# A change to a kernel

A Trainium2 kernel in Tile. Each change is traced through the code before it is run; then its result is given, and at the end why.

## The inputs

From the reference program:

~~~python
D_MODEL = 2048
BATCH = 1
SEQ = 256
DEPTH = 1
S5_WIDTH = D_MODEL // 2
S5_GROUP = 16
S5_GROUPS = S5_WIDTH // S5_GROUP
S5_STATE = 64
S5_DT_MIN = 0.001
S5_DT_MAX = 0.1
DN_HEADS = 8
DN_DK = 128
DN_DV = 128
DN_QK_WIDTH = DN_HEADS * DN_DK
DN_V_WIDTH = DN_HEADS * DN_DV
DN_CONV = 4
DN_CHUNK = 64
DN_DT_MIN = 0.001
DN_DT_MAX = 0.1
FFN_DIM = 5632
FFN_CONV = 3
NORM_EPS = 1e-6
OFF_U = S5_WIDTH
OFF_QKV = OFF_U + 2 * DN_QK_WIDTH + DN_V_WIDTH
OFF_Z = OFF_QKV + DN_V_WIDTH
OFF_BETA = OFF_Z + DN_HEADS
OFF_ALPHA = OFF_BETA + DN_HEADS
OFF_GS = OFF_ALPHA + D_MODEL
N_IN = OFF_GS + D_MODEL
SPLITS = [OFF_U, OFF_QKV, OFF_Z, OFF_BETA, OFF_ALPHA, OFF_GS]
D_MIX = D_MODEL
D_POOL = D_MIX // 2
POOL_WINDOWS = (2, 4, 8, 16)
N_POOL_GROUPS = len(POOL_WINDOWS)
POOL_GROUP_DIM = D_POOL // N_POOL_GROUPS
D_GLA = D_MIX - D_POOL
GLA_HEADS = 4
GLA_DV = D_GLA // GLA_HEADS
GLA_DK_TOTAL = D_GLA // 2
GLA_DK = GLA_DK_TOTAL // GLA_HEADS
GLA_GATE_RANK = 16
CHUNK = 64
D_FF = 5632
def setup_inputs(seed=0):
    out = dict(first_inputs(seed))
    for name, value in second_inputs(seed + 1).items():
        if name != "x":
            out[name + "_2"] = value
    return out
def setup_inputs(seed=0):
    import zlib
    import numpy as np
    out = dict(_drawn_inputs(seed))
    spreads = {}
    factors = {'mix_norm_w': 3.553,
     's5_log_dt': 32.184,
     's5_a_re': 64.0,
     's5_a_im': 32.008,
     's5_b_re': 44.0,
     's5_b_im': 46.04,
     's5_c_re': 44.688,
     's5_c_im': 45.016,
     'dn_norm_w': 7.213,
     'ffn_norm_w': 3.218,
     'ffn1_norm_2': 3.116,
     'b_alpha_2': 8.0,
     'gla_norm_2': 22.491,
     'ffn2_norm_2': 8.0,
     'final_norm_2': 8.491,
     'pool_scale_2': 3.169}
    for name, (base, spread) in spreads.items():
        noise = np.random.default_rng([zlib.crc32(name.encode()), seed]).standard_normal(out[name].shape)
        drawn = base * np.exp(spread * noise) if base else spread * noise
        out[name] = __import__('jax').numpy.asarray(drawn.astype(out[name].dtype))
    for name, factor in factors.items():
        out[name] = (out[name] * factor).astype(out[name].dtype)
    return out
~~~

## The kernel

This version passes the check below. Parts that the changes do not touch are left out, as marked.

~~~python
import math
from contextlib import ExitStack
import numpy as np
import concourse.bass as bass
import concourse.tile as tile
from concourse import mybir
from concourse._compat import with_exitstack
F32 = mybir.dt.float32
F32R = mybir.dt.float32r
I32 = mybir.dt.int32
AF = mybir.ActivationFunctionType
ALU = mybir.AluOpType
PSUM = bass.MemoryType.PSUM
P = 128
T = 256
D = 2048
KT = D // P
EPS = 1e-6
HEADS = 8
FT = 44
NS = 32
PC = {}
# ... lines 23 to 31 left out
NPC = _n
CC = {}
# ... lines 34 to 37 left out
NCC = _n
NC1 = P
@with_exitstack
def tile_kernel(ctx: ExitStack, tc: tile.TileContext, A, out, cfg=None):
# ... lines 42 to 45 left out
    const = ctx.enter_context(tc.tile_pool(name="const", bufs=1))
    wp = ctx.enter_context(tc.tile_pool(name="wp", bufs=3))
    hp = ctx.enter_context(tc.tile_pool(name="hp", bufs=2))
    xp = ctx.enter_context(tc.tile_pool(name="xp", bufs=1))
    ev = ctx.enter_context(tc.tile_pool(name="ev", bufs=2))
    pg = ctx.enter_context(tc.tile_pool(name="pg", bufs=4, space=PSUM))
    px = ctx.enter_context(tc.tile_pool(name="px", bufs=4, space=PSUM))
    def bank():
        return px.tile([P, 512], F32, tag="side", name="side")
    def v3(ap, b):
        return ap.rearrange("p (a b) -> p a b", b=b)
    prm = const.tile([P, NPC], F32, name="prm")
    def quarter(q, name, keep=None):
        t = xp.tile([P, 4, T], F32, tag=f"x{q}", name=f"{name}{q}")
        if keep is not None:
            keep.append(t)
        return [t[:, i, :] for i in range(4)]
    def load_w(src, n=1024):
        raw = wp.tile([P, n], F32, tag="wr", bufs=cfg.get("wr", 4), name="wr")
        sp.dma_start(out=raw, in_=src)
        return raw
    x0, xq0 = [], []
    for q in range(4):
        t = xp.tile([P, 4, T], F32, tag=f"x{q}", name=f"x{q}")
# ... lines 70 to 75 left out
    def par(name, i=0, n=1):
        o, _ = PC[name]
        return prm[:, o + i : o + i + n]
    ones_mean = const.tile([P, P], F32, name="ones_mean")
    pool_e.memset(ones_mean, 1.0 / D)
    ones = const.tile([P, P], F32, name="ones")
    pool_e.memset(ones, 1.0)
    epst = const.tile([P, 2], F32, name="epst")
    pool_e.memset(epst[:, 0:1], EPS)
    pool_e.memset(epst[:, 1:2], EPS * EPS * P)
    warm = const.tile([P, 2], F32, name="warm")
    def warm_sqrt():
        act.activation(warm, epst, AF.Sqrt)
    warm_sqrt()
    ident = const.tile([P, P], F32, name="ident")
    sp.dma_start(out=ident, in_=A["ident"])
    def split_w(src, n=1024):
        raw = load_w(src, n)
        hi = wp.tile([P, n], F32R, tag="wh", bufs=cfg.get("wh", 3), name="wh")
        lo = wp.tile([P, n], F32R, tag="wl", bufs=cfg.get("wl", 3), name="wl")
        with tc.high_priority(offset=cfg.get("hpo", 600)):
            act.copy(out=hi, in_=raw)
            dve.tensor_tensor(out=lo, in0=raw, in1=hi.bitcast(F32), op=ALU.subtract)
        return hi, lo
    def split_x(dst, src):
        act.copy(out=dst[:, 0, :], in_=src)
        dve.tensor_tensor(out=dst[:, 1, :], in0=src, in1=dst[:, 0, :].bitcast(F32), op=ALU.subtract)
    def mm3(ps, wh, wl, xt, first, last):
        pe.matmul(ps, wl, xt[:, 0, :], start=first, stop=False)
        pe.matmul(ps, wh, xt[:, 1, :], start=False, stop=False)
        pe.matmul(ps, wh, xt[:, 0, :], start=False, stop=last)
    def gemm(srcs, xts):
        ps = pg.tile([P, T], F32, tag="pt", name="pt")
        n = len(xts)
        k = 0
        for s in srcs:
            hi, lo = split_w(s)
            h3, l3 = v3(hi, P), v3(lo, P)
            for j in range(8):
                mm3(ps, h3[:, j, :], l3[:, j, :], xts[k], k == 0, k == n - 1)
                k += 1
        return ps
    def gemm2(srcs, xts):
        ps = pg.tile([P, 2, T], F32, tag="pt", name="pt2")
# ... lines 120 to 130 left out
    def low_half(ps, scale=1.0):
        t = ev.tile([P, T], F32, tag="e0", bufs=3, name="lowh")
        act.activation(t, ps[:, 1, :], AF.Copy, scale=scale)
        return t
    def join(o, ps):
        add(o, ps[:, 0, :], low_half(ps))
    def gemm_f32(raws, xs):
        ps = pg.tile([P, T], F32, tag="pt", name="pt")
        for i, raw in enumerate(raws):
            r3 = v3(raw, P)
            for j in range(8):
                k = 8 * i + j
                pe.matmul(ps, r3[:, j, :], xs[k], start=k == 0, stop=k == len(xs) - 1)
        return ps
    def rsqrt(r, s, t):
        act.activation(r, s, AF.Sqrt)
        dve.reciprocal(out=r, in_=r)
        mul(t, s, r)
        mul(t, t, r)
        ts(t, t, -0.5, ALU.mult, 1.5, ALU.add)
        mul(r, r, t)
    def rstd_of(acc, pre=None, ps=None):
# ... lines 153 to 155 left out
        r = ev.tile([P, T], F32, tag="rstd", bufs=2, name="rstd")
        a = ev.tile([P, T], F32, tag="e0", bufs=3, name="ra")
        b = ev.tile([P, T], F32, tag="e1", bufs=3, name="rb")
# ... lines 159 to 166 left out
    def square(k, xk, acc):
        if k == 0:
            act.activation(acc, xk, AF.Square)
        else:
            sq = ev.tile([P, T], F32, tag="sq", name="sq")
            act.activation(sq, xk, AF.Square)
            dve.tensor_tensor(out=acc, in0=acc, in1=sq, op=ALU.add)
    def rstd_tok(acc, pre=None, sb=True):
# ... lines 175 to 177 left out
        c = ev2.tile([P, 4, 2], F32, tag="rc", bufs=2, name="rc")
# ... lines 179 to 189 left out
        rd = ev2.tile([P, 2, P], F32, tag="rdg", bufs=1, name="rdg")
# ... lines 191 to 196 left out
        b = ev.tile([P, T], F32, tag="rstd", bufs=2, name="rstd")
# ... lines 198 to 200 left out
        def __init__(self):
            self.acc = None
        def add(self, k, xk):
            if k == 0:
                self.acc = new_acc()
            square(k, xk, self.acc)
            if k == KT - 2:
                act.activation(warm, self.acc[:, 0:2], AF.Sqrt)
        def rstd(self):
            return rstd_tok(self.acc)[0]
    def norm_block(k, xk, gain):
        g = par(gain, k)
        h = hp.tile([P, 2, T], F32R, tag=f"h{k}", name=f"h{k}")
        act.activation(h[:, 0, :], xk, AF.Copy, scale=g)
        dve.scalar_tensor_tensor(out=h[:, 1, :], in0=xk, scalar=g, in1=h[:, 0, :].bitcast(F32),
                                 op0=ALU.mult, op1=ALU.subtract)
        return h
    def new_acc():
        return ev2.tile([P, T], F32, tag="acc", bufs=2, name="acc")
    def scratch(i, shape, name):
        return hp.tile(shape, F32, tag=f"h{8 + i}", name=name)
    lanes = [[], []]
    side = lanes[0]
    credit = [0.0]
    def pump(n):
        credit[0] += n
        while credit[0] >= 1.0:
            credit[0] -= 1.0
            for lane in lanes:
                while lane:
                    try:
                        next(lane[0])
                        break
                    except StopIteration:
                        lane.pop(0)
    def drain():
        while any(lanes):
            pump(1)
    def mul(o, a, b):
        dve.tensor_tensor(out=o, in0=a, in1=b, op=ALU.mult)
    def add(o, a, b):
        dve.tensor_tensor(out=o, in0=a, in1=b, op=ALU.add)
    def sub(o, a, b):
        dve.tensor_tensor(out=o, in0=a, in1=b, op=ALU.subtract)
    def ts(o, a, s1, op0, s2=None, op1=None):
        if op1 is None:
            dve.tensor_scalar(out=o, in0=a, scalar1=s1, scalar2=None, op0=op0)
        else:
            dve.tensor_scalar(out=o, in0=a, scalar1=s1, scalar2=s2, op0=op0, op1=op1)
    def stt(o, a, s, b, op0, op1):
        dve.scalar_tensor_tensor(out=o, in0=a, scalar=s, in1=b, op0=op0, op1=op1)
    MAGIC = 12582912.0
    def exp_acc(o, src, tmp):
        xx, kk, r, p = tmp(), tmp(), tmp(), tmp()
        ts(xx, src, 89.0, ALU.min, -104.0, ALU.max)
        ts(kk, xx, 1.4426950408889634, ALU.mult, MAGIC, ALU.add)
        ts(kk, kk, -MAGIC, ALU.add)
        stt(r, kk, -0.693359375, xx, ALU.mult, ALU.add)
        stt(r, kk, 2.12194440e-4, r, ALU.mult, ALU.add)
        ts(p, r, 1.0 / 5040.0, ALU.mult)
# ... lines 261 to 264 left out
        ts(r, r, -MAGIC, ALU.add)
        sub(kk, kk, r)
        i1 = tmp(I32)
        ts(i1, r, 127.0, ALU.add, 8388608.0, ALU.mult)
# ... lines 269 to 272 left out
    def log1p_exp_negabs(o, src, tmp):
        e, z, z2 = o, tmp(), tmp()
        act.activation(e, src, AF.Abs)
        act.activation(e, e, AF.Exp, scale=-1.0)
        ts(z, e, 2.0, ALU.add)
        dve.reciprocal(out=z, in_=z)
        mul(z, z, e)
        mul(z2, z, z)
        ts(o, z2, 2.0 / 17.0, ALU.mult)
        for k in range(7, 0, -1):
            stt(o, o, 2.0 / (2 * k + 1), z2, ALU.add, ALU.mult)
        stt(o, o, 2.0, z, ALU.add, ALU.mult)
    def wsrc(name, b, n=2):
        return [A[name][n * b + i] for i in range(n)]
    mctx = ExitStack()
    mp = mctx.enter_context(tc.tile_pool(name="mp", bufs=1))
    xg = [scratch(i, [P, 2, T], "xg") for i in range(8)]
    xg = [t[:, i, :] for t in xg for i in range(2)]
    ps = bank()
    for q in range(4):
        sq = [hp.tile([P, 2, T], F32, tag=f"h{2 * q + i}", name="sq0") for i in range(2)]
        for k in range(4 * q, 4 * q + 4):
            act.activation(xg[k], x0[k], AF.Copy, scale=par("mix_norm", k))
        act.activation(sq[0], xq0[q][:, 0:2, :], AF.Square)
        mul(sq[1], xq0[q][:, 2:4, :], xq0[q][:, 2:4, :])
        add(sq[1], sq[1], sq[0])
        add(sq[0][:, 0, :], sq[1][:, 0, :], sq[1][:, 1, :])
        pe.matmul(ps[:, :T], ones_mean, sq[0][:, 0, :], start=q == 0, stop=q == 3)
    u = mp.tile([P, 8, T], F32, tag="g0", name="u")
    nu = cfg.get("nu", 4)
    first = [gemm_f32(raw0 if b == 0 else [load_w(s) for s in wsrc("w_u", b)], xg) for b in range(nu)]
    r0 = rstd_of(None, ps=ps)
    for b in range(nu):
        mul(u[:, b, :], first[b], r0)
    hs = []
    for k in range(KT):
        h = hp.tile([P, 2, T], F32R, tag=f"h{k}", name=f"h{k}")
        stt(x0[k], x0[k], par("mix_norm", k), r0, ALU.mult, ALU.mult)
        split_x(h, x0[k])
        hs.append(h)
    def gemm_u():
        for b in range(nu, 8):
            ps = gemm(wsrc("w_u", b), hs)
            act.copy(out=u[:, b, :], in_=ps)
    ys = [None] * 8
    def put_ys(kt):
        y = hp.tile([P, 2, T], F32R, tag=f"h{kt if kt < 4 else kt + 4}", name=f"ys{kt}")
        split_x(y, u[:, kt, :])
        ys[kt] = y
    cst = mctx.enter_context(tc.tile_pool(name="cst", bufs=1))
    cs_t = [cst.tile([P, NC1], F32, name="cs_t")]
    sp.dma_start(out=cs_t[0], in_=A["cst"][:, :NC1])
    def con(name, i=0, n=P):
        o = CC[name][0] + i * P
        return cs_t[0][:, o : o + n] if o < NC1 else cs_t[1][:, o - NC1 : o - NC1 + n]
    ea = cst.tile([P, 8], F32, name="ea")
    s5ctx = ExitStack()
    sp_ = s5ctx.enter_context(tc.tile_pool(name="s5", bufs=2))
    def s5():
        cw = 40
        cnt = [0]
        pts = [scratch(i, [P, 512], "s5p") for i in range(4)]
        def tmp(dt=F32, w=NS):
            i = cnt[0]
            cnt[0] += 1
            t = pts[i // 12][:, cw * (i % 12) : cw * (i % 12) + w]
            return t if dt is F32 else t.bitcast(dt)
        lr, li = par("s5_re", 0, NS), par("s5_im", 0, NS)
        dts = tmp(w=40)
        ldt = tmp(w=40)
        dve.tensor_copy(out=ldt[:, :NS], in_=par("log_dt", 0, NS))
        dve.tensor_copy(out=ldt[:, NS:], in_=par("a_log", 0, 8))
        exp_acc(dts, ldt, lambda dt=F32: tmp(dt, 40))
        dve.tensor_copy(out=ea, in_=dts[:, NS:])
        dt = dts[:, :NS]
        mag = cst.tile([P, NS], F32, name="mag")
        z = tmp()
        mul(z, lr, dt)
        exp_acc(mag, z, tmp)
        yield
        th, n, r, q2, odd, r2, s, c = (tmp() for _ in range(8))
        mul(th, li, dt)
        ts(n, th, 2.0 / math.pi, ALU.mult, MAGIC, ALU.add)
        ts(n, n, -MAGIC, ALU.add)
        c1 = 1.5703125
        c2 = float(np.float32(np.round((math.pi / 2 - c1) * 2.0**22) / 2.0**22))
        c3 = math.pi / 2 - c1 - c2
        stt(r, n, -c1, th, ALU.mult, ALU.add)
        stt(r, n, -c2, r, ALU.mult, ALU.add)
        stt(r, n, -c3, r, ALU.mult, ALU.add)
        ts(q2, n, 0.25, ALU.mult, -0.375, ALU.add)
        ts(q2, q2, MAGIC, ALU.add)
        ts(q2, q2, -MAGIC, ALU.add)
        stt(n, q2, -4.0, n, ALU.mult, ALU.add)
        ts(q2, n, 1.5, ALU.is_ge)
        stt(odd, q2, -2.0, n, ALU.mult, ALU.add)
        mul(r2, r, r)
        ts(s, r2, 1.0 / 362880.0, ALU.mult)
        for k in (-1.0 / 5040.0, 1.0 / 120.0, -1.0 / 6.0):
            stt(s, s, k, r2, ALU.add, ALU.mult)
        stt(s, s, 1.0, r, ALU.add, ALU.mult)
        ts(c, r2, -1.0 / 3628800.0, ALU.mult)
        for k in (1.0 / 40320.0, -1.0 / 720.0, 1.0 / 24.0, -0.5):
            stt(c, c, k, r2, ALU.add, ALU.mult)
        ts(c, c, 1.0, ALU.add)
        ev_, so, co = tmp(), tmp(), tmp()
        ts(ev_, odd, -1.0, ALU.mult, 1.0, ALU.add)
        t1, t2 = tmp(), tmp()
        mul(t1, s, ev_)
        mul(t2, c, odd)
        add(so, t1, t2)
        mul(t1, c, ev_)
        mul(t2, s, odd)
        add(co, t1, t2)
        ts(q2, q2, -2.0, ALU.mult, 1.0, ALU.add)
        mul(so, so, q2)
        ts(odd, odd, -2.0, ALU.mult, 1.0, ALU.add)
        mul(q2, q2, odd)
        mul(co, co, q2)
        yield
        nr, ni, den, kr, ki = th, n, r, tmp(), tmp()
        mul(nr, mag, co)
        ts(nr, nr, -1.0, ALU.add)
        mul(ni, mag, so)
        mul(den, lr, lr)
        mul(t1, li, li)
        add(den, den, t1)
        dve.reciprocal(out=den, in_=den)
        mul(t1, nr, lr)
        mul(t2, ni, li)
        add(kr, t1, t2)
        mul(kr, kr, den)
        mul(t1, ni, lr)
        mul(t2, nr, li)
        sub(ki, t1, t2)
        mul(ki, ki, den)
        pw = cst.tile([P, 3, 8, NS], F32, name="pw")
        def unit(l, cc, ss):
            mul(t1, cc, cc)
            mul(t2, ss, ss)
            add(t1, t1, t2)
            ts(t1, t1, -0.5, ALU.mult, 1.5, ALU.add)
            mul(pw[:, 0, l, :], cc, t1)
            mul(pw[:, 1, l, :], ss, t1)
            ts(pw[:, 2, l, :], pw[:, 1, l, :], -1.0, ALU.mult)
        unit(0, co, so)
        for l in range(1, 8):
            a, b = pw[:, 0, l - 1, :], pw[:, 1, l - 1, :]
            mul(co, a, a)
            mul(so, b, b)
            sub(co, co, so)
            mul(so, a, b)
            ts(so, so, 2.0, ALU.mult)
            unit(l, co, so)
        yield
        cc_ = mp.tile([P, NS, 2, 32], F32, tag="z", name="cmat")
        sp.dma_start(out=cc_, in_=A["s5_c"])
        w = mp.tile([P, 2, NS, 32], F32, tag="g1", name="wsm")
        krb = kr.unsqueeze(2).to_broadcast([P, NS, 32])
        kib = ki.unsqueeze(2).to_broadcast([P, NS, 32])
        ta, tb = w[:, 0], w[:, 1]
        mul(ta, cc_[:, :, 0, :], kib)
        mul(tb, cc_[:, :, 1, :], krb)
        mul(cc_[:, :, 0, :], cc_[:, :, 0, :], krb)
        for i in range(2):
            t3 = scratch(4 + i, [P, 16, 32], "t3")
            ci = cc_[:, 16 * i : 16 * i + 16]
            mul(t3, ci[:, :, 1, :], kib[:, 16 * i : 16 * i + 16])
            sub(ci[:, :, 0, :], ci[:, :, 0, :], t3)
        stt(cc_[:, :, 1, :], ta, -1.0, tb, ALU.mult, ALU.subtract)
        yield
        wr, wi = w[:, 0], w[:, 1]
        dve.memset(wr[:, :, 0:1], 1.0)
        dve.memset(wi[:, :, 0:1], 0.0)
        for l in range(5):
            n_ = 1 << l
            cb = pw[:, 0, l, :].unsqueeze(2).to_broadcast([P, NS, n_])
            sb = pw[:, 1, l, :].unsqueeze(2).to_broadcast([P, NS, n_])
            ta, tb = (scratch(4 + i, [P, NS, 16], "t3")[:, :, :n_] for i in range(2))
            mul(ta, wr[:, :, :n_], cb)
            mul(tb, wi[:, :, :n_], sb)
            sub(wr[:, :, n_ : 2 * n_], ta, tb)
            mul(ta, wr[:, :, :n_], sb)
            mul(tb, wi[:, :, :n_], cb)
            add(wi[:, :, n_ : 2 * n_], ta, tb)
        yield
        for kt in range(8):
            xs = [scratch(j, [P, 2, T], "xs") for j in range(4)]
            for j in range(4):
                s_ = 4 * kt + j
                bm = sp_.tile([P, 2, P], F32, tag="bm", bufs=2, name="bm")
                sp.dma_start(out=bm, in_=A["s5_b"][s_])
                pb = bank()
                p2 = v3(pb, T)
                for c in range(2):
                    pe.matmul(p2[:, c, :], bm[:, c, :], u[:, kt, :], start=True, stop=True)
                wt = sp_.tile([P, 2, T], F32, tag="wt", name="wt")
                act.copy(out=wt[:, :, 0:32], in_=w[:, :, s_, :])
                for l in range(5, 8):
                    n_ = 1 << l
                    tm = sp_.tile([P, 2, P], F32, tag="tm", name="tm")
                    cc1, ss1, ns1 = (pw[:, i, l, s_ : s_ + 1] for i in range(3))
                    act.activation(tm[:, 0, :n_], wt[:, 0, :n_], AF.Copy, scale=cc1)
                    act.activation(tm[:, 1, :n_], wt[:, 0, :n_], AF.Copy, scale=ss1)
                    stt(wt[:, 0, n_ : 2 * n_], wt[:, 1, :n_], ns1, tm[:, 0, :n_], ALU.mult, ALU.add)
                    stt(wt[:, 1, n_ : 2 * n_], wt[:, 1, :n_], cc1, tm[:, 1, :n_], ALU.mult, ALU.add)
                yield
                wre = wt[:, 0, :].unsqueeze(1).to_broadcast([P, 2, T])
                wim = wt[:, 1, :].unsqueeze(1).to_broadcast([P, 2, T])
                t1 = scratch(4, [P, 2, T], "t1")
                t2 = scratch(5, [P, 2, T], "t2")
                mul(t1, p2, wre)
                mul(t2, p2, wim)
                add(t1[:, 0, :], t1[:, 0, :], t2[:, 1, :])
                sub(t1[:, 1, :], t1[:, 1, :], t2[:, 0, :])
                yield
                zz = scratch(6, [P, 2, T], "zz")
                mb = mag[:, s_ : s_ + 1].to_broadcast([P, T])
                for c in range(2):
                    dve.tensor_tensor_scan(out=zz[:, c, :], data0=mb, data1=t1[:, c, :], initial=0.0,
                                           op0=ALU.mult, op1=ALU.add)
                t1 = scratch(4, [P, 2, T], "t1")
                t2 = scratch(5, [P, 2, T], "t2")
                mul(t1, zz, wre)
                mul(t2, zz, wim)
                sub(xs[j][:, 0, :], t1[:, 0, :], t2[:, 1, :])
                add(xs[j][:, 1, :], t1[:, 1, :], t2[:, 0, :])
                yield
            yp = bank()
            for c in range(2):
                for j in range(4):
                    pe.matmul(yp[32 * j : 32 * j + 32, :T], cc_[:, 4 * kt + j, c, :], xs[j][:, c, :],
                              start=c == 0, stop=c == 1, tile_position=(0, 32 * j))
            y = u[:, kt, :]
            stt(y, y, par("s5_d", kt), yp[:, :T], ALU.mult, ALU.add)
            act.activation(y, y, AF.Gelu)
            if kt < 4:
                put_ys(kt)
            yield
    side.append(s5())
    pump(cfg.get("pre", 5))
    gemm_u()
    if stop == "s5":
        drain()
        o = ev.tile([P, 8, T], F32, tag="dbg", bufs=1, name="dbg")
        for k in range(8):
            add(o[:, k, :], ys[k][:, 0, :].bitcast(F32), ys[k][:, 1, :].bitcast(F32))
            sp.dma_start(out=out[k], in_=o[:, k, :])
        s5ctx.close()
        mctx.close()
        return
    cpool = [None]
    def conv(ps, rstd, taps, n, dst):
        e = ps
        if rstd is not None:
            e = cpool[0].tile([P, T], F32, tag="e3", bufs=2, name="ce")
            join(e, ps)
            mul(e, e, rstd)
        act.activation(dst, e, AF.Copy, scale=taps(n - 1))
        for i in range(1, n):
            stt(dst[:, i:], e[:, : T - i], taps(n - 1 - i), dst[:, i:], ALU.mult, ALU.add)
    rate, rate2 = cfg.get("rate", 2), cfg.get("rate2", 4)
    qk, vv = [], []
    for hd in range(HEADS):
        t = mp.tile([P, 2, T], F32, tag=f"qk{hd}", name=f"qk{hd}")
        v = mp.tile([P, T], F32, tag=f"v{hd}", name=f"v{hd}")
        for part, dst in ((0, t[:, 1, :]), (1, t[:, 0, :]), (2, v)):
            b = 3 * hd + part
            if b % cfg.get("nat", 100) == cfg.get("nat", 100) - 1:
                ps = gemm_f32([load_w(s) for s in wsrc("w_qkv", b)], x0)
            else:
                ps = gemm(wsrc("w_qkv", b), hs)
            act.copy(out=dst, in_=ps)
            pump(rate)
        qk.append(t)
        vv.append(v)
    raw = wp.tile([P, KT * 16], F32, tag="wr", bufs=cfg.get("wr", 4), name="wba")
    sp.dma_start(out=raw, in_=A["w_ba"])
    bh = wp.tile([P, KT * 16], F32R, tag="wh", bufs=cfg.get("wh", 3), name="wbah")
    bl = wp.tile([P, KT * 16], F32R, tag="wl", bufs=cfg.get("wl", 3), name="wbal")
    act.copy(out=bh, in_=raw)
    sub(bl, raw, bh.bitcast(F32))
    ps = pg.tile([P, T], F32, tag="pt", name="pt")
    for k in range(KT):
        mm3(ps[:16, :], v3(bh, 16)[:, k, :], v3(bl, 16)[:, k, :], hs[k], k == 0, k == KT - 1)
    ba = cst.tile([16, T], F32, name="ba")
    act.copy(out=ba, in_=ps[:16, :])
    beta = cst.tile([P, 2, 8], F32, name="beta")
    gc = cst.tile([P, 2, 8], F32, name="gc")
    ngc = cst.tile([P, 2, 8], F32, name="ngc")
    negc = cst.tile([P, 2, 8], F32, name="negc")
    etl = cst.tile([P, 8], F32, name="etl")
    def dn_gates():
        pt = bank()
        p3 = v3(pt[:, :32], 16)
        for t in range(2):
            pe.transpose(p3[:, t, :], ba[:, P * t : P * t + P], ident[:16, :16])
        sm = cst.tile([P, 6, 2, 8], F32, name="sm")
        act.activation(beta, p3[:, :, 0:8], AF.Sigmoid)
        xa, g = sm[:, 0], sm[:, 1]
        add(xa, p3[:, :, 8:16], par("dt_bias", 0, 8).unsqueeze(1).to_broadcast([P, 2, 8]))
        cnt = [2]
        def tmp():
            cnt[0] += 1
            return sm[:, cnt[0] - 1].rearrange("p a b -> p (a b)")
        x2, g2 = (a.rearrange("p a b -> p (a b)") for a in (xa, g))
        log1p_exp_negabs(g2, x2, tmp)
        stt(g2, x2, 0.0, g2, ALU.max, ALU.add)
        stt(g, g, -1.0, ea.unsqueeze(1).to_broadcast([P, 2, 8]), ALU.mult, ALU.mult)
        yield
        pc = bank()
        pe.matmul(pc[:, :16], con("utri"), g2, start=True, stop=True)
        pe.matmul(pc[:, 16:24], ones, g[:, 0, :], start=True, stop=True)
        f = lambda a: a.rearrange("p a b -> p (a b)")
        dve.tensor_copy(out=f(gc), in_=pc[:, :16])
        ts(f(ngc), f(gc), -1.0, ALU.mult)
        act.activation(f(negc), f(gc), AF.Exp)
        ts(f(negc), f(negc), -1.0, ALU.mult)
        sub(etl, pc[:, 16:24], gc[:, 0, :])
        act.activation(etl, etl, AF.Exp)
        yield
    br = []
    for m in range(KT):
        ps = gemm(wsrc("w_gs", m), hs)
        if m % 4 == 0:
            br += quarter(m // 4, "br")
        t = br[m]
        act.activation(t, ps, AF.Sigmoid)
        pump(rate)
    zt = mp.tile([P, 8, T], F32, tag="zt", name="zt")
    for m in range(8):
        ps = gemm(wsrc("w_z", m), hs)
        act.activation(zt[:, m, :], ps, AF.Silu)
        pump(rate)
    gts = [hp.tile([P, 2, T], F32, tag=f"h{4 + i}", name=f"gd{i}") for i in range(4)]
    gts = [t[:, i, :] for t in gts for i in range(2)]
    def gate(m, t):
        ps = gemm(wsrc("w_gd", m), hs)
        act.activation(t, ps, AF.Sigmoid)
    for m in range(8):
        gate(m, gts[m])
        pump(rate)
    drain()
    for kt in range(4, 8):
        put_ys(kt)
    s5ctx.close()
    dctx = ExitStack()
    dp = dctx.enter_context(tc.tile_pool(name="dn", bufs=1))
    cs_t.append(dp.tile([P, NCC - NC1], F32, name="cs_d"))
    sp.dma_start(out=cs_t[1], in_=A["cst"][:, NC1:])
    dsc2 = mp.tile([P, 2048], F32, tag="z", name="dsc2")
    ydn = [None] * HEADS
    mean_v = cst.tile([P, P], F32, name="mean_v")
    pool_e.memset(mean_v, 1.0 / P)
    eps_q = cst.tile([P, P], F32, name="eps_q")
    pool_e.memset(eps_q, EPS * P)
    def bc4(a):
        return a.unsqueeze(1).to_broadcast([P, 4, P])
    def dn_pair(h0):
        ch = h0 // 2 % 2
        for h in range(h0, h0 + 2):
            for part, t in ((0, qk[h][:, 1, :]), (1, qk[h][:, 0, :]), (2, vv[h])):
                b = 3 * h + part
                c = ev.tile([P, T], F32, tag="e1", bufs=3, name="cc")
                conv(t, None, lambda i: par("dn_conv", 4 * b + i), 4, c)
                act.activation(t, c, AF.Silu)
            yield
        dtd, nt, x, xt, at = (v3(a, P) if a is not None else scratch(4 + ch, [P, 4, P], "dsc4")
                                 for a in dsl[4 * ch : 4 * ch + 4] + [None])
        qg = dp.tile([P, 2, P], F32, tag="qg", bufs=2, name="qg")
        ssk = dp.tile([P, 8, 4], F32, tag="ssk", bufs=2, name="ssk")
        for hh in range(2):
            h = h0 + hh
            gd = dp.tile([P, 2, P], F32, tag="gd", bufs=1, name="gd")
            for t in range(2):
                act.activation(gd[:, t, :], ident, AF.Copy, scale=gc[:, t, h : h + 1])
            gp = bank()
            g3 = v3(gp[:, :T], P)
            pe.matmul(gp[:, :T], ones, gd.rearrange("p a b -> p (a b)"), start=True, stop=True)
            for t in range(2):
                stt(dtd[:, 2 * hh + t, :], g3[:, t, :], ngc[:, t, h : h + 1], con("lowmask"), ALU.add, ALU.add)
            act.activation(qg[:, hh, :], g3[:, 1, :], AF.Exp)
            mul(qg[:, hh, :], qg[:, hh, :], qk[h][:, 1, P:])
        act.activation(dtd, dtd, AF.Exp)
        yield
        kqs = []
        for hh in range(2):
            h = h0 + hh
            kq = bank()
            kq4 = kq.rearrange("p (t c i) -> p t c i", t=2, c=2)
            kqs.append(kq4)
            for t in range(2):
                pe.matmul(kq4[:, t], qk[h][:, 0, P * t : P * t + P], qk[h][:, :, P * t : P * t + P],
                          start=True, stop=True)
                gj = dp.tile([P, P], F32, tag="junk", bufs=1, name="junk")
                dve.scalar_tensor_tensor(out=gj, in0=kq4[:, t, 0, :], scalar=1.0, in1=ident,
                                         op0=ALU.mult, op1=ALU.mult,
                                         accum_out=ssk[:, 0, 2 * hh + t : 2 * hh + t + 1])
        s_, nk, rk, rk2, brk, brk2, etk, tm = (ssk[:, i, :] for i in range(8))
        ts(s_, s_, EPS, ALU.add)
        act.activation(nk, s_, AF.Sqrt)
        dve.reciprocal(out=rk, in_=nk)
        mul(rk, rk, s_)
        add(nk, nk, rk)
        ts(nk, nk, 0.5, ALU.mult)
        dve.reciprocal(out=rk, in_=nk)
        dve.reciprocal(out=rk2, in_=s_)
        for hh in range(2):
            sl = slice(2 * hh, 2 * hh + 2)
            mul(brk[:, sl], rk[:, sl], beta[:, :, h0 + hh])
            mul(brk2[:, sl], rk2[:, sl], beta[:, :, h0 + hh])
            mul(etk[:, 2 * hh : 2 * hh + 1], rk[:, 2 * hh : 2 * hh + 1], etl[:, h0 + hh : h0 + hh + 1])
        for hh in range(2):
            for t in range(2):
                q = 2 * hh + t
                stt(nt[:, q, :], kqs[hh][:, t, 0, :], brk2[:, q : q + 1], dtd[:, q, :], ALU.mult, ALU.mult)
                stt(at[:, q, :], kqs[hh][:, t, 1, :], rk[:, q : q + 1], dtd[:, q, :], ALU.mult, ALU.mult)
        yield
        pt = bank()
        p4 = v3(pt, P)
        for q in range(4):
            pe.transpose(p4[:, q, :], nt[:, q, :], ident)
        stt(x, p4, -1.0, bc4(con("lev", 0)), ALU.mult, ALU.mult)
        add(x, x, bc4(ident))
        stt(xt, nt, -1.0, bc4(con("lev0t")), ALU.mult, ALU.mult)
        add(xt, xt, bc4(ident))
        yield
        for l in range(1, 7):
            pa = v3(bank(), P)
            for q in range(4):
                pe.matmul(pa[:, q, :], nt[:, q, :], x[:, q, :], start=True, stop=True)
            p1 = dtd
            mul(p1, pa, bc4(con("lev", l)))
            yield
            pb = v3(bank(), P)
            for q in range(4):
                pe.matmul(pb[:, q, :], p1[:, q, :], xt[:, q, :], start=True, stop=True)
            sub(xt, xt, pb)
            yield
            if l < 6:
                pc = v3(bank(), P)
                for q in range(4):
                    pe.transpose(pc[:, q, :], xt[:, q, :], ident)
                act.copy(out=x, in_=pc)
        for hh in range(2):
            h = h0 + hh
            pv = bank()
            pv3 = v3(pv, P)
            for t in range(2):
                pe.transpose(pv3[:, t, :], vv[h][:, P * t : P * t + P], ident)
            pe.transpose(pv3[:, 2, :], qk[h][:, 0, :P], ident)
            vt = v3(dsc2[:, 1024 + 512 * ch : 1408 + 512 * ch], P)
            q = 2 * hh
            for t in range(2):
                act.activation(vt[:, t, :], pv3[:, t, :], AF.Copy, scale=nk[:, q + t : q + t + 1])
            act.activation(vt[:, 2, :], pv3[:, 2, :], AF.Copy, scale=etk[:, q : q + 1])
            yield
            pu = bank()
            pu3 = v3(pu, P)
            st = x if hh == 0 else dtd
            vn0, s1, v1, vn1 = (st[:, i, :] for i in range(4))
            pe.matmul(pu3[:, 0, :], xt[:, q, :], vt[:, 0, :], start=True, stop=True)
            act.activation(vn0, pu3[:, 0, :], AF.Copy, scale=brk[:, q : q + 1])
            pe.matmul(pu3[:, 1, :], vt[:, 2, :], vn0, start=True, stop=True)
            act.copy(out=s1, in_=pu3[:, 1, :])
            yield
            pe.matmul(pu3[:, 2, :], qk[h][:, 0, P:], s1, start=True, stop=True)
            stt(v1, pu3[:, 2, :], negc[:, 1, h : h + 1], vt[:, 1, :], ALU.mult, ALU.add)
            pe.matmul(pu3[:, 3, :], xt[:, q + 1, :], v1, start=True, stop=True)
            act.activation(vn1, pu3[:, 3, :], AF.Copy, scale=brk[:, q + 1 : q + 2])
            yield
            po = bank()
            pe.matmul(po[:, :P], vn0, at[:, q, :], start=True, stop=True)
            pe.matmul(po[:, P:T], s1, qg[:, hh, :], start=True, stop=False)
            pe.matmul(po[:, P:T], vn1, at[:, q + 1, :], start=False, stop=True)
            sq = v3(dsc2[:, 512 * ch : 512 * ch + 512], T)
            act.activation(sq[:, 0, :], po[:, :T], AF.Square)
            act.activation(sq[:, 1, :], qk[h][:, 1, :], AF.Square)
            pr = bank()
            pe.matmul(pr[:, :T], eps_q, sq[:, 1, :], start=True, stop=False)
            pe.matmul(pr[:, :T], mean_v, sq[:, 0, :], start=False, stop=True)
            r = dp.tile([P, T], F32, tag="rd", bufs=2, name="rd")
            act.activation(r, pr[:, :T], AF.Sqrt, bias=epst[:, 1:2])
            dve.reciprocal(out=r, in_=r)
            mul(r, r, po[:, :T])
            stt(zt[:, h, :], r, par("dn_norm"), zt[:, h, :], ALU.mult, ALU.mult)
            y = mp.tile([P, 2, T], F32R, tag=f"qk{h}", name=f"ydn{h}")
            split_x(y, zt[:, h, :])
            ydn[h] = y
            yield
    dsc = [mp.tile([P, 4, 512], F32, tag=f"g{i}", name=f"dsc{i}") for i in range(2)]
    dsl = [d[:, i, :] for d in dsc for i in range(4)]
    side.append(dn_gates())
    pump(2)
    for h0 in range(0, HEADS, 2):
        lanes[h0 // 2 % 2].append(dn_pair(h0))
    for m in range(KT):
        pa = gemm(wsrc("w_glu", 2 * m, 1), ys[:8])
        pb = gemm(wsrc("w_glu", 2 * m + 1, 1), ys[:8])
        t = ev.tile([P, T], F32, tag="e0", bufs=3, name="glu")
        act.activation(t, pb, AF.Sigmoid)
        mul(t, pa, t)
        mul(br[m], br[m], t)
        pump(rate2)
    g2 = [hp.tile([P, 2, T], F32, tag=f"h{i}", name=f"ge{i}") for i in range(4)]
    gts += [t[:, i, :] for t in g2 for i in range(2)]
    for m in range(8, KT):
        gate(m, gts[m])
        pump(rate2)
    drain()
    mg = []
    for m in range(KT):
        gm = gts[m]
        ps = gemm(wsrc("w_dn", m, 1), ydn)
        t = ev.tile([P, T], F32, tag="e0", bufs=3, name="mg")
        mul(t, ps, gm)
        add(t, t, br[m])
        y = hp.tile([P, 2, T], F32R, tag=f"h{m}", name=f"mg{m}")
# ... lines 791 to 794 left out
    ev2 = ctx.enter_context(tc.tile_pool(name="ev2", bufs=2))
# ... lines 796 to 798 left out
    for m in range(KT):
        if m % 4 == 0:
            xi4 = ev2.tile([P, 4, T], F32, tag="xin", bufs=1, name="xin")
# ... lines 802 to 813 left out
    def ffn(up, down, hs, rstd, conv_w, scale, fin):
        with tc.tile_pool(name="hid", bufs=2) as hd:
            cpool[0] = hd
            late = [rstd]
            def up_group(c):
                tiles = []
                for i in range(max(8 * c - 4, 0), 8 * c + 4):
                    a = ev.tile([P, T], F32, tag="e1", bufs=3, name="fa")
                    b = ev2.tile([P, T], F32, tag="e2", bufs=2, name="fb")
# ... lines 823 to 836 left out
                    y = hd.tile([P, 2, T], F32R, tag=f"hid{i % 8}", name=f"hid{i}")
# ... lines 838 to 841 left out
            def put(m, ps, last):
                if scale is None:
                    lo = low_half(ps)
                    add(xs_[m], ps[:, 0, :], xs_[m])
                else:
                    lo = low_half(ps, scale)
                    stt(xs_[m], ps[:, 0, :], scale, xs_[m], ALU.mult, ALU.add)
                add(xs_[m], xs_[m], lo)
                if last:
                    fin(m)
            def down_group(c, tiles):
                if len(tiles) == 8:
                    for m in range(KT):
                        put(m, gemm2([A[down][KT * (c - 1) + 8 + m]], tiles), c == 5)
                    return
                for m2 in range(KT // 2):
                    hi, lo = split_w(A[down][m2])
                    h3, l3 = v3(hi, P), v3(lo, P)
                    for j in range(2):
                        ps = gemm2([(h3[:, 4 * j : 4 * j + 4, :], l3[:, 4 * j : 4 * j + 4, :])], tiles)
                        put(2 * m2 + j, ps, False)
            prev = up_group(0)
            for c in range(1, 6):
                cur = up_group(c)
                drain()
                down_group(c - 1, prev)
                prev = cur
            down_group(5, prev)
    h2 = [None] * KT
    n1, n2 = Norm(), Norm()
    def fin1(m):
        n1.add(m, xs_[m])
        act.activation(xs_[m], xs_[m], AF.Copy, scale=par("final_norm", m))
        h2[m] = norm_block(m, xs_[m], "ffn1_norm")
        n2.add(m, xs_[m])
    ffn("f_up", "f_down", hs, nrm.rstd, "ffn_conv", None, fin1)
    hs = h2
    def late1():
        r1, c1 = rstd_tok(n1.acc)
        r2, _ = rstd_tok(n2.acc, pre=c1)
        def scale_x():
            for k in range(KT):
                mul(xs_[k], xs_[k], r1)
                if k % 4 == 3:
                    yield
        side.append(scale_x())
        return r2
# ... lines 889 to 894 left out
    def fin2(m):
        h3[m] = norm_block(m, xs_[m], "mix_norm_2")
        n3.add(m, xs_[m])
# ... lines 898 to 904 left out
    gp_ = m2.enter_context(tc.tile_pool(name="gla", bufs=1))
    cst2 = gp_.tile([P, NC2], F32, name="cst2")
    sp.dma_start(out=cst2, in_=A["cst2"])
    wal = gp_.tile([16, 4, P], F32, name="wal")
    sp.dma_start(out=wal, in_=A["w_alpha"])
    wpl = gp_.tile([P, 4, 2, T], F32, name="wpl")
# ... lines 911 to 915 left out
    mean_g = gp_.tile([P, P], F32, name="mean_g")
    pool_e.memset(mean_g, 1.0 / 256.0)
    raw = wp.tile([P, KT * 16], F32, tag="wr", bufs=cfg.get("wr", 4), name="wgr")
    sp.dma_start(out=raw, in_=A["w_r"])
    bh = wp.tile([P, KT * 16], F32R, tag="wh", bufs=cfg.get("wh", 3), name="wgrh")
    bl = wp.tile([P, KT * 16], F32R, tag="wl", bufs=cfg.get("wl", 3), name="wgrl")
    act.copy(out=bh, in_=raw)
    sub(bl, raw, bh.bitcast(F32))
    ps = pg.tile([P, T], F32, tag="pt", name="pt")
    for k in range(KT):
        mm3(ps[:16, :], v3(bh, 16)[:, k, :], v3(bl, 16)[:, k, :], hs[k], k == 0, k == KT - 1)
    rm = n3.rstd()
    gr = gp_.tile([16, T], F32, name="gr")
    mul(gr, ps[:16, :], rm[:16, :])
    sg = gp_.tile([P, 8, T], F32, name="sg")
    ymix = [None] * KT
    def gla_head(hd, q, k, vts):
        lg = [scratch(i, [P, 2, T], "lg") for i in range(2)]
        xl, la = lg[0][:, 0, :], lg[0][:, 1, :]
        pa = bank()
# ... lines 936 to 938 left out
        def tmp():
            cnt[0] += 1
            return lg[1][:, cnt[0], :]
        log1p_exp_negabs(la, xl, tmp)
        stt(la, xl, 0.0, la, ALU.min, ALU.subtract)
        yield
        ex = [scratch(2 + i, [P, 2, T], "ex") for i in range(2)]
        qd, ki, kt, bc = ex[0][:, 0, :], ex[0][:, 1, :], ex[1][:, 0, :], ex[1][:, 1, :]
        dve.tensor_tensor_scan(out=bc, data0=reset, data1=la, initial=0.0, op0=ALU.mult, op1=ALU.add)
        bl_ = gp_.tile([P, 8], F32, tag="bl", bufs=2, name="bl")
        ts(bl_[:, 0:4], v3(bc, 64)[:, :, 63], 0.0625, ALU.mult)
        act.activation(bl_[:, 4:8], bl_[:, 0:4], AF.Exp)
        act.activation(qd, bc, AF.Exp, scale=0.0625)
        act.activation(ki, bc, AF.Exp, scale=-0.0625)
        for c in range(4):
            act.activation(kt[:, 64 * c : 64 * c + 64], bc[:, 64 * c : 64 * c + 64], AF.Exp, scale=-0.0625,
                           bias=bl_[:, c : c + 1])
        mul(qd, qd, q)
        mul(ki, ki, k)
        mul(kt, kt, k)
        qp = gp_.tile([P, 3, P], F32, tag="qp", bufs=2, name="qp")
        pool_e.memset(qp, 0.0)
# ... lines 961 to 965 left out
        for t in range(2):
            pe.transpose(pb[:, P * t : P * t + P], kt[:, P * t : P * t + P], ident)
        ktt = gp_.tile([P, 3, P], F32, tag="ktt", bufs=2, name="ktt")
        for c in range(3):
            t = c // 2
            act.activation(ktt[:, c, :], pb[:, P * t : P * t + P], AF.Copy, scale=half[:, c % 2 : c % 2 + 1])
        pv = v3(bank(), T)
        for t in range(2):
            for f in range(2):
                pe.transpose(pv[:, t, P * f : P * f + P], vts[f][:, P * t : P * t + P], ident)
        vt = scratch(4, [P, 2, T], "vtg")
        act.copy(out=vt, in_=pv)
        yield
# ... lines 979 to 981 left out
        sc = gp_.tile([P, 2, P], F32, tag="sc", bufs=2, name="sc")
# ... lines 983 to 985 left out
        st = gp_.tile([P, 3, T], F32, tag="st", bufs=1, name="st")
# ... lines 987 to 996 left out
        for f in range(2):
# ... lines 998 to 1002 left out
            pe.matmul(po3[:, f, P:T], st[:, 2, fs], qp[:, 2, :], start=False, stop=True)
        sq = scratch(5, [P, 2, T], "sqg")
        act.activation(sq, po3, AF.Square)
        pr = bank()
        for f in range(2):
            pe.matmul(pr[:, :T], mean_g, sq[:, f, :], start=f == 0, stop=f == 1)
        r = gp_.tile([P, T], F32, tag="rg", bufs=2, name="rg")
# ... lines 1010 to 1015 left out
    for hd in range(4):
        hq = gp_.tile([P, T], F32, name=f"gq{hd}")
        hk = gp_.tile([P, T], F32, name=f"gk{hd}")
        hv = [gp_.tile([P, T], F32, name=f"gv{hd}_{f}") for f in range(2)]
        for j, t in enumerate((hq, hk, *hv)):
            ps = gemm(wsrc("w_gla", 4 * hd + j), hs)
            if j == 0:
# ... lines 1023 to 1028 left out
    def pool_group(g, up):
        w = 1 << g
        cur = up
        for i in range(g + 1):
            n = 1 << i
            nx = gp_.tile([P, 2, 16 + T], F32, tag="pw", bufs=2, name="pw")
# ... lines 1035 to 1037 left out
        pl = gp_.tile([P, 2, T], F32, tag="pl", bufs=1, name="pl")
        mul(pl, cur[:, :, 16:], v3(rcnt, T)[:, g, :].unsqueeze(1).to_broadcast([P, 2, T]))
        sub(pl, pl, up[:, :, 16:])
        pp = v3(bank(), T)
        for d in range(2):
            for c in range(2):
                pe.matmul(pp[:, d, :], wpl[:, g, c, P * d : P * d + P], pl[:, c, :], start=c == 0, stop=c == 1)
            y = hp.tile([P, 2, T], F32R, tag=f"h{2 * g + d}", name=f"yp{g}_{d}")
            s_ = par("pool_scale", 2 * g + d)
            act.activation(y[:, 0, :], pp[:, d, :], AF.Copy, scale=s_)
            stt(y[:, 1, :], pp[:, d, :], s_, y[:, 0, :].bitcast(F32), ALU.mult, ALU.subtract)
            ymix[2 * g + d] = y
    for g in range(4):
        up = gp_.tile([P, 2, 16 + T], F32, tag="up", bufs=2, name="up")
# ... lines 1052 to 1057 left out
    for m in range(8):
# ... lines 1059 to 1061 left out
        pump(1)
    drain()
    h4 = [None] * KT
    for m in range(KT):
        ps = gemm([A["w_om"][2 * m]], ymix[:8])
        add(xs_[m], ps, xs_[m])
    for m in range(8):
        y = hp.tile([P, 2, T], F32R, tag=f"h{8 + m}", name=f"yg{m}")
# ... lines 1070 to 1083 left out
    def fin3(m):
        n5.add(m, xs_[m])
        act.activation(xs_[m], xs_[m], AF.Copy, scale=par("final_norm_2", m))
    ffn("f2_up", "f2_down", hs, n4.rstd, None, 0.5, fin3)
    r, _ = rstd_tok(n5.acc, sb=False)
# ... lines 1089 to 1094 left out
def layout(i):
    f = {k: np.asarray(v) for k, v in i.items()}
    def kn(w):
        k, n = w.shape
        a = w.reshape(k // 1024, 8, P, n // P, P).transpose(3, 0, 2, 1, 4)
        return np.ascontiguousarray(a).reshape(-1, P, 1024)
    def vec(v):
        return v.reshape(-1, P).T
# ... lines 1103 to 1110 left out
    def blocks(w):
        return w.reshape(w.shape[0], -1, P).transpose(2, 1, 0)
    qkv = np.stack([np.arange(P) + P * (h + 8 * part) for h in range(HEADS) for part in range(3)]).reshape(-1)
    F = FT * P
# ... lines 1115 to 1117 left out
    def st(a):
        return a.reshape(NS, 2, 64).transpose(1, 2, 0).reshape(P, NS)
# ... lines 1120 to 1125 left out
    c = np.zeros((2, 64, NS, 2, 2, 16), np.float32)
    for r, n in enumerate(("s5_c_re", "s5_c_im")):
        a = f[n][0].reshape(NS, 2, 16, 64)
        for g in range(2):
            c[g, :, :, r, g, :] = a[:, g].transpose(2, 0, 1)
    o["s5_c"] = c.reshape(P, NS, 2, 32)
    b = np.zeros((8, 4, 4, 2, 16, 2, 2, 64), np.float32)
    for r, n in enumerate(("s5_b_re", "s5_b_im")):
        a = f[n][0].reshape(8, 4, 2, 64, 16)
        for j in range(4):
# ... lines 1136 to 1138 left out
    def cols(w, *parts):
        return w[:, np.concatenate([np.arange(a, b) for a, b in parts])]
# ... lines 1141 to 1144 left out
    def narrow(a):
        return np.ascontiguousarray(a.reshape(KT, P, 16).transpose(1, 0, 2)).reshape(P, KT * 16)
# ... lines 1147 to 1153 left out
    def down(a):
        main = a[4 * P :].reshape(5, 8, P, KT, P).transpose(0, 3, 2, 1, 4).reshape(-1, P, 1024)
        head = a[: 4 * P].reshape(4, P, 8, 2, P).transpose(2, 1, 3, 0, 4).reshape(-1, P, 1024)
        return np.concatenate([head, main])
# ... lines 1158 to 1174 left out
def consts2():
    c = np.zeros((P, NC2), np.float32)
    i, j = np.arange(P)[:, None], np.arange(P)[None, :]
    c[:, 0:P] = ((i <= j) & (i // 64 == j // 64)).astype(np.int32).view(np.float32)
    t = np.arange(T)
    c[:, P : P + T] = t % 64 != 0
    for g in range(4):
        c[:, P + T + g * T : P + 2 * T + g * T] = 1.0 / np.minimum(t + 1, 2 << g)
    c[:, P + 5 * T] = np.arange(P) < 64
    c[:, P + 5 * T + 1] = np.arange(P) >= 64
    return c
# ... lines 1186 to 1188 left out
    def put(name, m, k=0):
        c[:, CC[name][0] + k * P : CC[name][0] + (k + 1) * P] = m
# ... lines 1191 to 1199 left out
def kernel(**inputs):
# ... lines 1201 to 1204 left out
    aps = {n[3:]: nc.dram_tensor(n, a.shape, mybir.dt.from_np(a.dtype), kind="ExternalInput").ap()
           for n, a in arrays.items()}
    out = nc.dram_tensor("out", (KT, P, T), F32, kind="ExternalOutput").ap()
# ... lines 1208 to 1213 left out
~~~

## The check

Each version is built for the chip and then run in the instruction-level simulator with its race detector on. The run must end, and the outputs must be finite and agree with the reference within bounds. A version can fail by a data race, a semaphore race, a deadlock, NaN or inf, wrong values, a read of memory that it has not written, or a refusal by the build. The simulator fills memory that was never written with NaN and refuses most reads of bytes that still belong to an earlier tile. Tile gives a tile its slot at its first write; tiles of one tag take their slots in the order in which the code first writes them, while other ready work may be reordered; a deadlock over slots is found when the kernel is built.

## Change 1, to the kernel above

~~~diff
--- before.py
+++ after.py
@@ -457,7 +457,8 @@
             add(wi[:, :, n_ : 2 * n_], ta, tb)
         yield
         for kt in range(8):
-            xs = [scratch(j, [P, 2, T], "xs") for j in range(4)]
+            xa = [scratch(j, [P, 2, T], "xa") for j in range(4)]
+            xb = [scratch(j, [P, 2, T], "xb") for j in range(4)]
             for j in range(4):
                 s_ = 4 * kt + j
                 bm = sp_.tile([P, 2, P], F32, tag="bm", bufs=2, name="bm")
@@ -491,18 +492,18 @@
                 for c in range(2):
                     dve.tensor_tensor_scan(out=zz[:, c, :], data0=mb, data1=t1[:, c, :], initial=0.0,
                                            op0=ALU.mult, op1=ALU.add)
-                t1 = scratch(4, [P, 2, T], "t1")
-                t2 = scratch(5, [P, 2, T], "t2")
-                mul(t1, zz, wre)
-                mul(t2, zz, wim)
-                sub(xs[j][:, 0, :], t1[:, 0, :], t2[:, 1, :])
-                add(xs[j][:, 1, :], t1[:, 1, :], t2[:, 0, :])
+                mul(xa[j], zz, wre)
+                mul(xb[j], zz, wim)
                 yield
             yp = bank()
-            for c in range(2):
+            cre, cim = cc_[:, 4 * kt : 4 * kt + 4, 0, :], cc_[:, 4 * kt : 4 * kt + 4, 1, :]
+            cneg = sp_.tile([P, 4, 32], F32, tag="cneg", bufs=1, name="cneg")
+            act.activation(cneg, cre, AF.Copy, scale=-1.0)
+            for i, (cm, xx) in enumerate(((cre, [t[:, 0, :] for t in xa]), (cneg, [t[:, 1, :] for t in xb]),
+                                          (cim, [t[:, 1, :] for t in xa]), (cim, [t[:, 0, :] for t in xb]))):
                 for j in range(4):
-                    pe.matmul(yp[32 * j : 32 * j + 32, :T], cc_[:, 4 * kt + j, c, :], xs[j][:, c, :],
-                              start=c == 0, stop=c == 1, tile_position=(0, 32 * j))
+                    pe.matmul(yp[32 * j : 32 * j + 32, :T], cm[:, j, :], xx[j],
+                              start=i == 0, stop=i == 3, tile_position=(0, 32 * j))
             y = u[:, kt, :]
             stt(y, y, par("s5_d", kt), yp[:, :T], ALU.mult, ALU.add)
             act.activation(y, y, AF.Gelu)
~~~

### Trace

**Step 1. The hunks.**
- Hunk 1: `xs = [scratch(j, ...)]` becomes two lists, `xa` and `xb`, each `scratch(j, [P, 2, T], ...)` for j = 0..3. `scratch(i, ...)` gives `tag=f"h{8 + i}"` in `hp`, so both lists use tags h8..h11. Each tile is 2 KiB per partition.
- Hunk 2a: the second pair `t1`/`t2` (tags h12, h13) goes, with its subtract and add. `mul(xa[j], zz, wre)` and `mul(xb[j], zz, wim)` replace them.
- Hunk 2b: a new tile `cneg`, pool `sp_`, `bufs=1`, 4*32*4 = 512 bytes per partition, is written by the Scalar engine. The matmuls into `yp` go from 2 per quadrant to 4, with `start=i == 0` and `stop=i == 3`.

**Step 2. Is the algebra kept?**
The old code had `xs[:,0] = t1[:,0] - t2[:,1]` and `xs[:,1] = t1[:,1] + t2[:,0]`, with t1 = zz*wre and t2 = zz*wim, then cre·xs0 + cim·xs1. The new sum is cre·xa0 + (−cre)·xb1 + cim·xa1 + cim·xb0. Expanding the old form gives cre·t1_0 − cre·t2_1 + cim·t1_1 + cim·t2_0. The four terms match with their signs, so only rounding changes.

**Step 3. Are the `yp` accumulation groups sound?**
For i = 0, j runs 0..3 with start set, each into partitions 32j..32j+31. Those are four different quadrants of one bank, and the Trainium skill's PSUM page says the clearing of written bits reaches only the quadrants written, over the whole bank. So j = 1 does not clear j = 0's bits. For i = 1, 2 and 3 start is false and every write adds. The last, i = 3, j = 3, has stop set. `tile_position=(0, 32 * j)` matches each output's start partition.

**Step 4. Are the new operands legal and written?**
`cre` is `cc_[:, 4kt:4kt+4, 0, :]`, shape [128, 4, 32], with a free-dimension step; `cm[:, j, :]` is 32 contiguous floats, the same addresses as the old `cc_[:, 4 * kt + j, c, :]`. At kt = 0 it covers rows 0..3, at kt = 7 rows 28..31 of 32. `cneg` is filled whole by `act.activation(cneg, cre, AF.Copy, scale=-1.0)` before its reads; `bufs=1` makes kt+1's write wait for kt's matmuls, which do not depend on it. `xa[j]` and `xb[j]` are each filled whole by one `mul` with SBUF inputs. `cneg` adds 512 bytes; the space total cannot be formed with lines left out, and the growth is small.

**Step 5. How many slots do tags h8..h11 have, and who holds them?**
The pool is `hp = tc.tile_pool(name="hp", bufs=2)`, and `scratch` passes no `bufs`, so each tag has two slots. First writes of tag h8 in code order are:
1. `xg` from `scratch(0, ...)`, read by the `first` matmuls only.
2. `hs[8]`, from `h = hp.tile([P, 2, T], F32R, tag=f"h{k}", ...)` with `split_x`.
3. `pts[0]` ("s5p"), whose last uses are `krb`/`kib` and earlier.
4. Now `xa[0]`, then `xb[0]`, in trip kt = 0, j = 0.

Is `hs[8]` still needed there? `gemm_u` reads `hs`; so do the `w_qkv` gemms, the `w_ba` block, `w_gs`, `w_z` and `gate`, through `gemm(wsrc("w_gd", m), hs)`. The last is `gate(15, ...)`, in `for m in range(8, KT)`, after the whole `w_glu` loop. `hs` is rebound only later. So one of h8's two slots is `hs[8]`'s until gate 15's matmuls end.

**Step 6. Run kt = 0, j = 0.**
Slot A of h8: `hs[8]`. Slot B: `pts[0]`, free once the constants are done, then taken by `xa[0]` at `mul(xa[0], zz, wre)`. `mul(xb[0], zz, wim)` is a first write and needs a slot. Two ways exist:
- Slot B, on release of `xa[0]`. Its readers are the matmuls i = 0 and i = 2 of `yp`. In the same quadrant and bank, i = 2 follows i = 1, which reads `xb[0]`. Even apart from that order, could i = 0 and i = 2 for j = 0 run first? i = 1 and i = 2 accumulate into the same region of `yp`, a write-after-write that Tile tracks and keeps in code order, so i = 2 waits on `xb[0]`. This way is closed.
- Slot A, on release of `hs[8]`, that is after gate 15. This needs a further look, since ready work may be reordered.

The old code needed only one extra slot here: `xs[j]` took slot B, and the temporaries had their own tags h12..h14 beside `hs[12]`..`hs[14]`.

**Step 7. Can gate 15 run before `xb[0]` is written?**
Gate 15 writes a tile of tag "pt" in `pg`. Tiles of one tag are first written in code order, so the `w_glu` tiles `pa`, `pb` are first written before it. Those matmuls are `gemm(wsrc("w_glu", 2 * m, 1), ys[:8])`, starting on `ys[0]`. `ys[0]` comes from `put_ys(0)`, which reads `u[:, 0, :]` after `stt(y, y, par("s5_d", kt), yp[:, :T], ...)`. That needs the finished `yp`, which needs `xb[0]`. So:

`xb[0]` → slot of `hs[8]` → gate 15 → "pt" tiles of `w_glu` → `ys[0]` → `yp` of kt = 0 → `xb[0]`.

A second path gives the same loop: gates 8..15 evict into the `ge` tiles of tags h0..h3, whose first write follows `ys0`..`ys3` on those tags. Reordering cannot break it, as every edge is a data need, a tag order or a wait for a held slot.

**Step 8. Does a configuration value loosen this?**
`bufs=2` for `hp` is a printed literal, not a `cfg.get`. `cfg.get("pre", 5)` and the rates only move when the generator advances; the generator's own order and the late readers of `hs[8]` stay. Tags h9..h11 have the same shortage with `hs[9]`..`hs[11]`, reached for j = 1..3.

**Step 9. Do the removed lines leave another hazard?**
The second `t1`/`t2` pair took only waits on its own tags; `zz` is still read directly by two multiplies, and its next tile waits for both. Nothing else is exposed.

**Step 10. Weighing.**
The arithmetic, PSUM flags, operands and space show no fault. The slot count does: tags h8..h11 need three live tiles (`hs`, `xa`, `xb`) in two slots, and the release needed depends on the blocked write. It is met at the first trip, on every schedule, and would be found while building as a slot deadlock.

Verdict before the run: it deadlocks (chance of passing: 3 in 100).

### Result

The version deadlocked.

~~~text
DeadlockException: Deadlock detected!
Tile cneg_1941 (needed by I-1942, InstActivation from kernel.py::501) is waiting for a slot of tag 'cneg' (without tag= or offset=, a tile's tag is its name) of pool 's5' (bufs=1); all of that tag's slots are held by cneg_1401.
Tile dsc2_5697 (needed by I-6579, InstActivation from kernel.py::751) is waiting for a slot of tag 'z' of pool 'mp' (bufs=1); all of that tag's slots are held by cmat_517.
Tile wt_1151 (needed by I-1152, InstTensorCopy from kernel.py::471) is waiting for a slot of tag 'wt' (without tag= or offset=, a tile's tag is its name) of pool 's5' (bufs=2); all of that tag's slots are held by wt_897, wt_992.
Tile xb_888 (needed by I-986, InstTensorTensor from kernel.py::240) is waiting for a slot of tag 'h8' of pool 'hp' (bufs=2); all of that tag's slots are held by h8_284, xa_884.
Tile zz_1077 (needed by I-1078, InstTensorScalarPtr from kernel.py::493) is waiting for a slot of tag 'h14' of pool 'hp' (bufs=2); all of that tag's slots are held by h14_308, zz_982.
Tile bm_1843 (needed by I-1844, InstDMACopy from kernel.py::465) is waiting for a slot of tag 'bm' (without tag= or offset=, a tile's tag is its name) of pool 's5' (bufs=2); all of that tag's slots are held by bm_1589, bm_1686.
Tile side_1591 (needed by I-1592, InstMatmult from kernel.py::469) is waiting for a slot of tag 'side' (without tag= or offset=, a tile's tag is its name) of pool 'px' (bufs=4); all of that tag's slots are held by side_1148, side_1243, side_1400, side_1434.
Tile wh_6024 (needed by I-6026, InstTensorCopy from kernel.py::97) is waiting for a slot of tag 'wh' (without tag= or offset=, a tile's tag is its name) of pool 'wp' (bufs=3); all of that tag's slots are held by wh_5739, wh_5770, wh_5993.
Tile wr_6292 (needed by I-6293, InstDMACopy from kernel.py::65) is waiting for a slot of tag 'wr' (without tag= or offset=, a tile's tag is its name) of pool 'wp' (bufs=4); all of that tag's slots are held by wr_6022, wr_6123, wr_6154, wr_6261.
[cut]
~~~

## Trying a fix

Steps 5 to 7 found it: `xb_888`, tag `h8`, waits at I-986 while `h8_284` (`hs[8]`) and `xa_884` hold both slots. The repair can bound live products; issuing each `j`'s four matmuls at once frees both tiles and needs no larger pool. The message is cut.

~~~diff
--- before.py
+++ after.py
@@ -458,6 +458,8 @@
         yield
         for kt in range(8):
-            xa = [scratch(j, [P, 2, T], "xa") for j in range(4)]
-            xb = [scratch(j, [P, 2, T], "xb") for j in range(4)]
+            yp = bank()
+            cre, cim = cc_[:, 4 * kt : 4 * kt + 4, 0, :], cc_[:, 4 * kt : 4 * kt + 4, 1, :]
+            cneg = sp_.tile([P, 4, 32], F32, tag="cneg", bufs=1, name="cneg")
+            act.activation(cneg, cre, AF.Copy, scale=-1.0)
             for j in range(4):
                 s_ = 4 * kt + j
@@ -493,16 +495,13 @@
                     dve.tensor_tensor_scan(out=zz[:, c, :], data0=mb, data1=t1[:, c, :], initial=0.0,
                                            op0=ALU.mult, op1=ALU.add)
-                mul(xa[j], zz, wre)
-                mul(xb[j], zz, wim)
+                xa = scratch(j % 2, [P, 2, T], "xa")
+                xb = scratch(2 + j % 2, [P, 2, T], "xb")
+                mul(xa, zz, wre)
+                mul(xb, zz, wim)
+                for i, (cm, xx) in enumerate(((cre, xa[:, 0, :]), (cneg, xb[:, 1, :]),
+                                              (cim, xa[:, 1, :]), (cim, xb[:, 0, :]))):
+                    pe.matmul(yp[32 * j : 32 * j + 32, :T], cm[:, j, :], xx,
+                              start=i == 0, stop=i == 3, tile_position=(0, 32 * j))
                 yield
-            yp = bank()
-            cre, cim = cc_[:, 4 * kt : 4 * kt + 4, 0, :], cc_[:, 4 * kt : 4 * kt + 4, 1, :]
-            cneg = sp_.tile([P, 4, 32], F32, tag="cneg", bufs=1, name="cneg")
-            act.activation(cneg, cre, AF.Copy, scale=-1.0)
-            for i, (cm, xx) in enumerate(((cre, [t[:, 0, :] for t in xa]), (cneg, [t[:, 1, :] for t in xb]),
-                                          (cim, [t[:, 1, :] for t in xa]), (cim, [t[:, 0, :] for t in xb]))):
-                for j in range(4):
-                    pe.matmul(yp[32 * j : 32 * j + 32, :T], cm[:, j, :], xx[j],
-                              start=i == 0, stop=i == 3, tile_position=(0, 32 * j))
             y = u[:, kt, :]
             stt(y, y, par("s5_d", kt), yp[:, :T], ALU.mult, ALU.add)
~~~

Beside `hs`, each of h8 to h11 now needs one slot, released by matmuls that need no later product. Each quadrant's group closes before the next opens. `yp` is held across the `j` loop, leaving three side banks for `pb`. With `cneg` the s5 pool totals 8.5 KiB of printed tiles, likely below the dn pool that later takes its place. A space or rounding surprise remains, but weighs little. Chance of passing: 91 in 100.

The patched version passed the check.

The run confirms that two slots per tag suffice once `xa` and `xb` are on different tags and each `j` spends its products at once, and that `cneg` and the longer-held `yp` fit; it was not run on a chip. The patch cures the fault and keeps the four-term sum. It gives up keeping all eight products of a trip live: `j` and `j + 2` share slots, and `yp` occupies a side bank across the `j` loop.

## Why change 1 failed

The deciding rule comes from the code: `hp` is opened with `bufs=2`, and `scratch` gives one tag per index, so a tag can hold one new tile beside a long-lived one. A second can follow only if a holder's last reader does not need it. Before change 1 this loop put only `xs` on h8 to h11 beside `hs`, with `t1`, `t2` and `zz` on h12 to h14.

On a chip. The build stops while the instructions are being ordered, so no program exists and nothing reaches a chip.

The trace in hindsight. The forecast was right, by the true cause. Steps 5 to 7 decided it.

Step 5 is false on one harmless point: "whose last uses are `krb`/`kib` and earlier", said of `pts[0]`. `pts[0]` holds only the first 12 `tmp` results. The printed calls alone put `kr` and `ki` at indices 26 and 27 or later, so in `pts[2]` or beyond. `pts[0]` is last needed no later than `mul(th, li, dt)` or the second `exp_acc`, whose body is partly left out.

The result settles step 8: nothing loosened the two slots. The deadlocked build did not reach the arithmetic and PSUM flags of steps 2 and 3. The patched version keeps the four terms and their `start` and `stop` flags, finishes one quadrant before it starts the next, and passed.

To carry over. When one buffer list is split into two that live together, count per tag every tile alive at that moment, long-lived operands such as `hs` included, against `bufs`. Then ask whether each holder's last reader depends on the new tile's first write.
